# A change to a kernel

A Trainium2 kernel in raw Bass. Each change is traced through the code before it is run; then its result is given, and at the end why.

## The inputs

From the reference program:

~~~python
D_MODEL = 1024
BATCH = 1
SEQ = 256
DEPTH = 2
MEM_LEN = 256
EPS = 1e-6
SB_HEADS = 8
SB_HEAD_DIM = 64
SB_WIDTH = SB_HEADS * SB_HEAD_DIM
SB_BLOCK = 128
GLA_HEADS = 4
GLA_DK = 64
GLA_DV = 128
GLA_KW = GLA_HEADS * GLA_DK
GLA_VW = GLA_HEADS * GLA_DV
GLA_GATE_RANK = 16
GLA_GATE_TAU = 16.0
GLA_CHUNK = 64
CA_HEADS = 4
CA_HEAD_DIM = 128
CA_WIDTH = CA_HEADS * CA_HEAD_DIM
N_BRANCH = 3
IN_SPLITS = (SB_WIDTH, SB_WIDTH, SB_WIDTH, GLA_KW, GLA_KW, GLA_VW, GLA_GATE_RANK, GLA_VW, CA_WIDTH, N_BRANCH * D_MODEL)
IN_WIDTH = 3 * SB_WIDTH + 2 * GLA_KW + 2 * GLA_VW + GLA_GATE_RANK + CA_WIDTH + N_BRANCH * D_MODEL
D_FF = 2816
N_EXPERTS = 8
TOP_K = 2
D_FF_EXPERT = 3584
N_DENSE = (DEPTH + 1) // 2
N_MOE = DEPTH // 2
kernel_name = 'hybrid_sb_gla_memxattn_moe_trunk'
_drawn_inputs = setup_inputs
def setup_inputs(seed: int = 0) -> dict:
    key = jax.random.key(seed)
    ks = jax.random.split(key, 24)
    f32 = jnp.float32
    L = DEPTH
    def nrm(k, shape, fan_in):
        return jax.random.normal(k, shape, f32) * (fan_in ** -0.5)
    def gain(k, shape):
        return 1.0 + 0.1 * jax.random.normal(k, shape, f32)
    return {
        'x': jax.random.normal(ks[0], (BATCH, SEQ, D_MODEL), f32),
        'mem': jax.random.normal(ks[1], (BATCH, MEM_LEN, D_MODEL), f32),
        'mix_norm_g': gain(ks[2], (L, D_MODEL)),
        'w_in': nrm(ks[3], (L, D_MODEL, IN_WIDTH), D_MODEL),
        'sb_q_g': gain(ks[4], (L, SB_HEAD_DIM)),
        'sb_k_g': gain(ks[5], (L, SB_HEAD_DIM)),
        'gla_a_up': nrm(ks[6], (L, GLA_GATE_RANK, GLA_KW), GLA_GATE_RANK),
        'gla_a_b': 0.1 * jax.random.normal(ks[7], (L, GLA_KW), f32),
        'gla_o_g': gain(ks[8], (L, GLA_DV)),
        'ca_q_g': gain(ks[9], (L, CA_HEAD_DIM)),
        'ca_k_g': gain(ks[10], (L, CA_HEAD_DIM)),
        'mem_norm_g': gain(ks[11], (L, D_MODEL)),
        'w_mem_kv': nrm(ks[12], (L, D_MODEL, 2 * CA_WIDTH), D_MODEL),
        'w_br_sb': nrm(ks[13], (L, SB_WIDTH, D_MODEL), SB_WIDTH),
        'w_br_gla': nrm(ks[14], (L, GLA_VW, D_MODEL), GLA_VW),
        'w_br_ca': nrm(ks[15], (L, CA_WIDTH, D_MODEL), CA_WIDTH),
        'w_out': nrm(ks[16], (L, D_MODEL, D_MODEL), D_MODEL),
        'ffn_norm_g': gain(ks[17], (L, D_MODEL)),
        'ff_w_gate_up': nrm(ks[18], (N_DENSE, D_MODEL, 2 * D_FF), D_MODEL),
        'ff_w_down': nrm(ks[19], (N_DENSE, D_FF, D_MODEL), D_FF),
        'moe_w_router': nrm(ks[20], (N_MOE, D_MODEL, N_EXPERTS), D_MODEL),
        'moe_w_gate_up': nrm(ks[21], (N_MOE, N_EXPERTS, D_MODEL, 2 * D_FF_EXPERT), D_MODEL),
        'moe_w_down': nrm(ks[22], (N_MOE, N_EXPERTS, D_FF_EXPERT, D_MODEL), D_FF_EXPERT),
    }
def setup_inputs(seed=0):
    import zlib
    import numpy as np
    out = dict(_drawn_inputs(seed))
    spreads = {}
    factors = {'ca_q_g': 2.844}
    for name, (base, spread) in spreads.items():
        noise = np.random.default_rng([zlib.crc32(name.encode()), seed]).standard_normal(out[name].shape)
        drawn = base * np.exp(spread * noise) if base else spread * noise
        out[name] = __import__('jax').numpy.asarray(drawn.astype(out[name].dtype))
    for name, factor in factors.items():
        out[name] = (out[name] * factor).astype(out[name].dtype)
    return out
~~~

## The kernel

This version passes the check below. Parts that the changes do not touch are left out, as marked.

~~~python
from contextlib import ExitStack
import concourse.bass as bass
from concourse import mybir
F32 = mybir.dt.float32
F32R = mybir.dt.float32r
I32 = mybir.dt.int32
U32 = mybir.dt.uint32
ALU = mybir.AluOpType
ACT = mybir.ActivationFunctionType
AX = mybir.AxisListType
P = 128
SEQ, DM, MEM = 256, 1024, 256
NT = SEQ // P
KT = DM // P
LAYERS = 2
EPS = 1e-6
BW = 512
SB_HEADS, SB_DH = 8, 64
GLA_HEADS, GLA_DK, GLA_DV, GLA_CHUNK, GATE_RANK, GATE_TAU = 4, 64, 128, 64, 16, 16.0
CA_HEADS, CA_DH = 4, 128
BRANCHES = 3
D_FF, EXPERTS, D_EXP = 2816, 8, 3584
# ... lines 23 to 28 left out
RAW, SPLIT = 5, 5
# ... lines 30 to 33 left out
EXP_RAW, LOAD = 21, 3
# ... lines 35 to 38 left out
FF_BLOCKS = [(c, min(BW, D_FF - c)) for c in range(0, D_FF, BW)]
FF_PARTS = [FF_BLOCKS[:3], FF_BLOCKS[3:]]
FF_KT = 3 * BW // P
STEP = [(c, min(DM, D_EXP - c)) for c in range(0, D_EXP, DM)]
STEPS = len(STEP)
# ... lines 44 to 49 left out
LANE, LANES = 32, 4
OUT = DM // LANES
# ... lines 52 to 56 left out
def column(n):
    return slice(n, n + 1) if type(n) is int else bass.ds(n, 1)
def is_first(i):
    return type(i) is int and i == 0
WIDE_BLOCKS, FEW_BLOCKS = 3, 2
CAP, FEW = WIDE_BLOCKS * LANE, FEW_BLOCKS * LANE
BLOCKS_AT = (3, 2, 3, 2, 3, 3, 2)
# ... lines 64 to 66 left out
SLOTS = EXPERTS + OVER
# ... lines 68 to 73 left out
        self.slabs, self.width, self.banks, self.taker = slabs, width, banks, taker
# ... lines 75 to 85 left out
def product_table(w_in, w_mem_kv, w_br, w_out, ff_gu, ff_down):
    table = []
    def add(name, layer, kind, lhs, slabs, width, banks, taker):
# ... lines 89 to 91 left out
        p.before = [q for q in table if q.banks & banks][-3:]
# ... lines 93 to 96 left out
    turn = [0]
    def cols(name, layer, w, c, width, lhs, taker, pair=None):
# ... lines 99 to 108 left out
    def rows(name, layer, w, r, n, lhs, banks):
# ... lines 110 to 132 left out
def trunk(nc, x_in, mem_in, mix_norm_g, w_in, sb_q_g, sb_k_g, gla_a_up, gla_a_b, gla_o_g, ca_q_g,
# ... lines 134 to 138 left out
    PRE = len(flat)
# ... lines 140 to 142 left out
    with ExitStack() as ctx:
        def sb(name, shape, dt=F32):
            return ctx.enter_context(nc.sbuf_tensor(name, shape, dt))
        def sem(name):
            return ctx.enter_context(nc.semaphore(name))
        xs = sb("xs", [P, NT, DM])
# ... lines 149 to 153 left out
        nms, nrstd = sb("nms", [P, NT]), sb("nrstd", [P, NT])
        mem_rstd = sb("mem_rstd", [P, NT])
        ident = sb("ident", [P, P])
        neg_tri = sb("neg_tri", [P, P])
        neg_one = sb("neg_one", [P, P])
        rev_tri = sb("rev_tri", [P, P])
# ... lines 160 to 165 stand in the diff
                return trunk_only.enter_context(nc.sbuf_tensor(name, shape, dt))
            qT = early("qT", [P, 4, SEQ])
            kT = early("kT", [P, 4, SEQ])
# ... lines 169 to 178 left out
            gates = early("gates", [P, NT, DM])
# ... lines 180 to 189 left out
        exp_raw = sb("exp_raw", [P, EXP_RAW, EXP_SLAB])
        yf = sb("yf", [P, 2, WIDE_BLOCKS * OUT], F32R)
        hs = sb("hs", [P, WIDE_BLOCKS * STEP[0][1] // LANES])
        xf = sb("xf", [P, WIDE_BLOCKS * OUT])
        hf = sb("hf", [P, 2, WIDE_BLOCKS * STEP[0][1] // LANES])
        sel = sb("sel", [P, NT, CAP])
# ... lines 196 to 226 left out
        iota_c = rev_tri
# ... lines 228 to 233 left out
        E = EXPERTS
# ... lines 235 to 241 left out
        count, key, rank, cap, few = (sm(240 + 8 * i, E) for i in range(5))
# ... lines 243 to 245 left out
        slot_pos, slot_comb = sm(400, NT, SLOTS + 1), sm(432, NT, SLOTS + 1)
        before, excess, start_at = sm(464, E), sm(472, E), sm(480, E)
# ... lines 248 to 250 left out
        pa = ctx.enter_context(nc.psum_tensor("pa", [P, 4 * BW], F32))
        ps = ctx.enter_context(nc.psum_tensor("ps", [P, 4 * BW], F32))
        raw_ready = [sem(f"raw_ready{i}") for i in range(RAW)]
        hi_ready, lo_ready, slab_used = sem("hi_ready"), sem("lo_ready"), sem("slab_used")
        taken = {"act": sem("act_took"), "dve": sem("dve_took"), "rows": sem("tile_took")}
# ... lines 256 to 261 left out
        consts = sem("consts")
        norm_sq, norm_ms, norm_rs, norm_done = (sem(f"norm_{n}") for n in ("sq", "ms", "rs", "done"))
        turn_ready, turn_hi, turn_lo = sem("turn_ready"), sem("turn_hi"), sem("turn_lo")
        head_ms, head_rs, head_scaled, head_done = (sem(f"head_{n}") for n in (
            "ms", "rs", "scaled", "done"))
        sb_sp, sb_uu, sb_um, sb_min, sb_exp, sb_wm, sb_hi, sb_tri, sb_u_hi, sb_u_lo = (
            sem(f"sb_{n}") for n in ("softplus", "u", "u_masked", "arg", "weight", "weight_masked",
                                     "hi", "tri", "u_hi", "u_lo"))
        gla_lg, gla_la, gla_exp, gla_dec, gla_sc, gla_zero, gla_mask, gla_state, \
            gla_o, gla_scaled, gla_hi = (sem(f"gla_{n}") for n in (
                "lg", "la", "exp", "dec", "scores", "zero", "masked", "states", "o",
                "scaled", "hi"))
        ca_max, ca_exp, ca_scaled, ca_pt, ca_ptv, ca_hi = (sem(f"ca_{n}") for n in (
            "max", "exp", "scaled", "pT_act", "pT_dve", "hi"))
        branch_lo = sem("branch_lo")
        merge_step = sem("merge_step")
        ff_h, ff_hi, ff_lo = (sem(f"ff_{n}") for n in ("h", "hi", "lo"))
        act_step, dve_step, pool_step = sem("act_step"), sem("dve_step"), sem("pool_step")
        r_const, r_assign, r_gap, r_wd, r_table = (sem(f"route_{n}") for n in (
            "consts", "assigned", "gap", "weights", "table"))
# ... lines 282 to 288 stand in the diff
            "e_silu", "e_h", "e_turned", "y_ready", "scattered", "added"))
        y_hi, last_y = sem("y_hi"), sem("last_y")
        stored, tail_scattered = sem("stored"), sem("tail_scattered")
        first_ready = [sem(f"first_ready{i}") for i in range(FIRST_RAW)]
        more_ready = [sem(f"more_ready{i}") for i in range(EXP_RAW // LOAD)]
        end_ready = [sem(f"end_ready{i}") for i in range(EXP_SLABS - END)]
        def load_ready(i, j):
# ... lines 296 to 298 left out
            known = rounds * (len(BLOCKS_AT) - 1) - 1
# ... lines 300 to 304 left out
        def wait_slab(pe, i, j):
            if type(i) is int and i * EXP_SLABS + j < SINGLE:
                n = i * EXP_SLABS + j
                pe.wait_ge(first_ready[n % FIRST_RAW], 16 * (n // FIRST_RAW + 1))
            elif j >= END and type(i) is not int:
# ... lines 310 to 320 stand in the diff
            return lanes_wide(s) // LANE
        def gate_up(s, h, blocks):
            w = lanes_wide(s)
            return pa[:, 0:blocks * BW].rearrange("p (b c) -> p b c", c=BW)[:, :, h * w:(h + 1) * w]
# ... lines 325 to 409 left out
        def last_out(p):
            return p.name == "out" and p.layer == LAYERS - 1
        def first_out(p):
            return p.name == "out" and p.layer == 0
        LEFT, RIGHT = slice(0, BW), slice(BW, DM)
# ... lines 415 to 422 left out
        def residual(name, l, t):
            q = [q for q in table if q.name == name and q.layer == l][-1]
            return NT * (q.nth - 1) + t + 1
# ... lines 426 to 432 left out
        def hidden_tile(p):
            c = [q for q in table if q.name == "ff_up"].index(p)
            part = [x for x in FF_PARTS if FF_BLOCKS[c] in x][0]
            return (FF_BLOCKS[c][0] - part[0][0]) // P
        @block.sync
        def _(sp):
            sp.dma_start(hn[:, 0, :], memory_in[:, 0, :]).then_inc(first_tile[0], 16)
            sp.dma_start(gain[:, :], mem_norm_g[0].rearrange("(o d) -> o d", o=1)
                         .broadcast_to([P, DM])).then_inc(first_gain, 16)
            sp.dma_start(hn[:, 1, :], memory_in[:, 1, :]).then_inc(first_tile[1], 16)
# ... lines 443 to 450 stand in the diff
                        sp.wait_ge(branch_lo, BRANCHES + 2)
                    elif j == 4:
                        sp.wait_ge(ca_max, LAYERS)
                    elif j == 20:
                        sp.wait_ge(slab_used, branch1.end)
                    elif j == 5:
# ... lines 457 to 468 stand in the diff
                    sp.dma_start(exp_slots[j], moe_slabs[0, n // LOAD, :, n % LOAD, :])\
                        .then_inc(first_ready[n], 16)
                    yield
            def single_slabs(e, i, js):
                for j in js:
                    sp.wait_ge(slab_used, i * EXP_SLABS + (PRE + j + 1 - FIRST_RAW))
# ... lines 475 to 477 left out
            def expert_slabs(e, i, first=0):
                end = EXP_SLABS if type(i) is int else END
                for j in range(first, end, LOAD):
                    sp.wait_ge(slab_used, i * EXP_SLABS + (PRE + j + LOAD - EXP_RAW))
                    n, at = j % EXP_RAW, place(i, j)
# ... lines 483 to 486 left out
                for j in range(end, EXP_SLABS):
                    sp.wait_ge(slab_used, i * EXP_SLABS + (PRE + j + 1 - EXP_RAW))
# ... lines 489 to 492 left out
            for s, src in enumerate(flat):
                if s == 2:
                    sp.dma_start(xs[:, :, :], tokens).then_inc(x_loaded, 16)
# ... lines 496 to 501 stand in the diff
                if len(src.shape) == 3:
                    dst = dst.rearrange("p (k n) -> p k n", k=src.shape[1])
                sp.dma_start(dst, src).then_inc(raw_ready[s % RAW], 16)
                for _ in range(EARLY.get(PRE - s, 0)):
# ... lines 506 to 509 left out
            sp.wait_ge(r_table, 1)
# ... lines 511 to 525 left out
        def _(pool):
            steps = 0
            def link(ins):
                nonlocal steps
                steps += 1
                ins.then_inc(pool_step, 1)
                pool.wait_ge(pool_step, steps)
# ... lines 533 to 676 left out
            def side_work(p):
                l = p.layer
                for name in side_names(p):
                    yield name, (head_work() if name == "head" else sb_work(l) if name == "sb"
                                 else gla_work(l) if name == "gla" else ca_work(l) if name == "ca"
                                 else ff_work())
# ... lines 683 to 688 stand in the diff
                                    base=0, pattern=[[1, P]], channel_multiplier=-1))
            link(pool.iota(iota_c[:, :], pattern=[[1, P]], base=1, channel_multiplier=0,
                           allow_small_or_imprecise_dtypes=True))
# ... lines 692 to 702 left out
        def _(act):
            steps = 0
            def link(ins):
                nonlocal steps
                steps += 1
                ins.then_inc(act_step, 1)
                act.wait_ge(act_step, steps)
            def split(s):
                act.wait_ge(raw_ready[s % RAW], 16 * (s // RAW + 1))
                if s >= SPLIT:
                    act.wait_ge(slab_used, s - SPLIT + 1)
# ... lines 714 to 724 left out
            visits = 0
            def visit():
                nonlocal visits
# ... lines 728 to 735 stand in the diff
                nonlocal turns
                turns += 1
                act.wait_ge(turn_ready, turns)
# ... lines 739 to 757 left out
            def x_norm(l):
# ... lines 759 to 762 left out
                for t in range(NT):
                    if l > 0:
                        act.wait_ge(taken["rows"], residual("ff_down", l - 1, t))
                    square(xs, t)
            def x_turn(l):
                yield
                yield
                for t in range(NT):
                    turned(xt1, ps, t)
# ... lines 772 to 778 stand in the diff
                    .then_inc(route_act, 1)
            def edge(p, at):
                if (p.name, at) == ("branch2", "tile1"):
                    turned(xt0, ps, 0)
                elif (p.name, at) == ("out", "first") or (p is first_gate and at == "first"):
# ... lines 784 to 790 stand in the diff
                    route_left(0, 1)
                    act.preload_act_table_set("exp_and_others")
                    route_left(1, 2)
            def bank(p, t):
# ... lines 795 to 798 left out
            def product(p, side, finish):
# ... lines 800 to 805 left out
                act.wait_ge(slab_used, p.end)
# ... lines 807 to 822 left out
                if p.name == "gla_a":
                    at = min(p.banks) * BW
# ... lines 825 to 883 left out
            def gla_work(l):
# ... lines 885 to 912 left out
                for par in range(2):
                    src = ps[:, par * BW:(par + 1) * BW].rearrange("p (b t d) -> p t b d", b=2, t=NT)
# ... lines 915 to 928 left out
            def ca_work(l):
# ... lines 930 to 933 left out
                for a in range(NT * CA_HEADS):
                    if a == CA_HEADS:
                        yield
                    ins = act.activation(probs[:, a, :], ps[:, a * MEM:(a + 1) * MEM], ACT.Exp,
                                         bias=ms[:, a:a + 1], scale=CA_DH ** -0.5,
                                         accum_out=rstd[:, a:a + 1])
# ... lines 940 to 964 left out
            def side_work(p):
                l = p.layer
                for name in side_names(p):
                    yield name, (head_work() if name == "head" else sb_work(l) if name == "sb"
                                 else gla_work(l) if name == "gla" else ca_work(l) if name == "ca"
                                 else ff_work(p.width, hidden_tile(p)))
            in_order(side_work, product, {"start": start, "memory": memory, "x_norm": x_norm,
                                          "x_turn": x_turn, "ffn_tokens": ffn_norm})
            act.wait_ge(taken["rows"], residual("out", LAYERS - 1, 1))
            square(xs, 1)
            act.wait_ge(r_gap, 1)
            act.activation(wd, wd, ACT.Exp).then_inc(r_wd, 1)
            act.preload_act_table_set("silu_and_others")
            def output(n, blocks):
                act.wait_ge(slab_used, n * EXP_SLABS + PRE)
                act.activation(yf[:, 0, 0:blocks * OUT], ps[:, 0:blocks * OUT], ACT.Copy)\
                    .then_inc(y_hi, 1)
            def expert(i, blocks, blocks_ago, blocks_next):
# ... lines 983 to 985 left out
                for s in range(STEPS):
                    used += GU[s]
                    act.wait_ge(slab_used, used)
                    if s > 0 or not is_first(i):
                        act.wait_ge(e_turned, i * STEPS + s)
# ... lines 991 to 1004 left out
        def _(dve):
            steps = 0
            def link(ins):
                nonlocal steps
                steps += 1
                ins.then_inc(dve_step, 1)
                dve.wait_ge(dve_step, steps)
# ... lines 1012 to 1044 left out
            turns = 0
# ... lines 1046 to 1128 left out
            def take(p, t):
# ... lines 1130 to 1132 left out
                    dve.wait_ge(tile_done, tiles_done)
                elif not last_out(p):
                    dve.wait_ge(slab_used, p.end)
# ... lines 1136 to 1150 stand in the diff
                    link(dve.tensor_tensor(xs[:, t, LEFT], pa[:, t * DM:t * DM + BW],
                                           xs[:, t, LEFT], ALU.add))
                    route_gain(p.layer, t, LEFT)
                    dve.tensor_tensor(xs[:, t, RIGHT], pa[:, t * DM + BW:(t + 1) * DM],
                                      xs[:, t, RIGHT], ALU.add).then_inc(taken["rows"], 1)
                    dve.wait_ge(taken["rows"], count)
                    route_gain(p.layer, t, RIGHT)
                    return
                if p.name in ("out", "ff_down"):
                    dve.tensor_tensor(xs[:, t, :], pa[:, t * DM:(t + 1) * DM], xs[:, t, :], ALU.add)\
                        .then_inc(taken["rows"], 1)
                    dve.wait_ge(taken["rows"], count)
                    return
                b = int(p.name[-1])
                dve.wait_ge(taken["act"], acts_before(p))
                dst = hn if b == 0 else gates
                dve.tensor_tensor(dst[:, t, :], pa[:, t * DM:(t + 1) * DM], gates[:, t, :], ALU.mult)\
                    .then_inc(taken["rows"], 1)
                dve.wait_ge(taken["rows"], count)
# ... lines 1170 to 1267 left out
            def gla_work(l):
# ... lines 1269 to 1327 left out
                for t in range(NT):
                    cols = slice(t * P, (t + 1) * P)
# ... lines 1330 to 1374 left out
            def ff_work(width, k0):
# ... lines 1376 to 1379 left out
                for t in range(NT):
                    cols = slice(t * P, (t + 1) * P)
# ... lines 1382 to 1413 left out
            dve.tensor_tensor(assign, pick1, pick2, ALU.add).then_inc(r_assign, 1)
# ... lines 1415 to 1417 left out
            link(dve.scalar_tensor_tensor(out=pos, in0=pa[:, BW:BW + NT * E]
                                          .rearrange("p (t e) -> p t e", t=NT), scalar=1.0,
                                          in1=assign, op0=ALU.add, op1=ALU.mult))
            for t in range(NT):
                dve.tensor_scalar(sel[:, t, :], iota_c[:, 0:CAP], pos[:, t, 0:1], None,
                                  ALU.is_equal).then_inc(sel_ready, 1)
# ... lines 1424 to 1433 stand in the diff
            dve.tensor_tensor(wd, wd, nrstd[:, :], ALU.mult).then_inc(r_gap, 1)
            def slot_tables():
                dve.sem_inc(added, NT)
# ... lines 1437 to 1486 left out
                for t in range(NT):
                    link(dve.tensor_tensor(mtmp, mk, pos[:, t:t + 1, :].broadcast_to(every_slot),
                                           ALU.mult))
                    link(dve.tensor_reduce(slot_pos[:, t, 0:SLOTS], mtmp, AX.X, ALU.add))
                    link(dve.tensor_tensor(slot_pos[:, t, E:SLOTS], slot_pos[:, t, E:SLOTS], base,
                                           ALU.subtract))
                    link(dve.tensor_tensor(mtmp, mk, comb[:, t:t + 1, :].broadcast_to(every_slot),
# ... lines 1494 to 1499 stand in the diff
            by_lane = ps[:, :].rearrange("p (g t c) -> p g t c", g=LANES, t=NT)
            xs_lane = xs[:, :, :].rearrange("p t (g c) -> p t g c", g=LANES)
# ... lines 1502 to 1508 left out
            def choose(i, blocks):
                dve.wait_ge(selt_turned, i + 1)
                for b in range(blocks):
                    ins = dve.tensor_scalar(selT[:, b, :], ps[:, DM:DM + SEQ], row_no[:, b:b + 1],
# ... lines 1513 to 1521 stand in the diff
                                  yf[:, 0, 0:blocks * OUT].bitcast(F32), ALU.subtract)\
                    .then_inc(y_ready, 1)
            def expert(i, blocks, blocks_ago, blocks_next):
                used = i * EXP_SLABS + PRE
                if not is_first(i):
                    output_lo(i, blocks_ago)
                for s in range(STEPS):
# ... lines 1529 to 1531 left out
                    dve.wait_ge(slab_used, used)
                    dve.wait_ge(e_silu, i * STEPS + (s + 1))
                    dve.tensor_tensor(hidden_rows(s, blocks), gate_up(s, 1, blocks),
                                      hidden_rows(s, blocks), ALU.mult).then_inc(e_h, 1)
                    dve.wait_ge(e_h, i * STEPS + (s + 1))
# ... lines 1537 to 1560 left out
        def _(pe):
# ... lines 1562 to 1569 left out
            def turn_tokens(normed, banks, t, first=False):
# ... lines 1571 to 1576 left out
                src = start_x[t] if first else hn[:, t, :]
# ... lines 1578 to 1607 left out
            def turn_weighted(t):
# ... lines 1609 to 1612 left out
                pe.wait_ge(route_h, 2 * (t + 1))
                for k in range(KT):
                    ins = pe.transpose(ps[:, t * DM + k * P:t * DM + (k + 1) * P],
                                       hn[:, t, k * P:(k + 1) * P], ident[:, :])
# ... lines 1617 to 1634 stand in the diff
                ins.then_inc(route_logit, 1)
            def merged_turn(l, t):
                pe.wait_ge(merge_step, NT * (BRANCHES * (l + 1) - 1) + t + 1)
# ... lines 1638 to 1642 left out
            def product(p, side, finish):
                if p.name.startswith("branch"):
                    pe.wait_ge(branch_lo, BRANCHES * p.layer + int(p.name[-1]) + 1)
# ... lines 1646 to 1649 left out
                def ready(tiles):
                    if p.kind == "cols":
                        banks = {b + t for t in tiles}
                    else:
                        banks = {b + 2 * t + c for t in tiles for c in range(2)}
# ... lines 1655 to 1663 left out
                def multiply(n, tiles):
# ... lines 1665 to 1676 left out
                    for kk in range(per):
                        k = n * per + kk
                        for t in tiles:
                            hi, lo = (lhs[:, h, k, t * P:(t + 1) * P] for h in range(2))
                            for c in range(0, p.width, BW):
                                w = min(BW, p.width - c)
                                at = kk * p.width + c
# ... lines 1684 to 1690 left out
                def multiply_halves(group, t):
                    for c in range(2):
                        for i, n in enumerate(group):
                            s = p.first + n
                            hi, lo = (lhs[:, h, n, t * P:(t + 1) * P] for h in range(2))
                            at = slice(c * BW, (c + 1) * BW)
                            ins = passes(pa[:, t * DM + c * BW:t * DM + (c + 1) * BW], hi, lo,
                                         w_hi[:, s % SPLIT, at], w_lo[:, s % SPLIT, at],
                                         False, n == kts - 1)
# ... lines 1700 to 1709 stand in the diff
                            ready(range(NT))
                        multiply(group[0], range(NT)).then_inc(slab_used, 1)
                        side()
                        continue
                    for t in range(NT):
# ... lines 1715 to 1721 left out
                        for i, n in enumerate(group):
                            ins = multiply(n, [t])
                            last = n == group[-1]
                            if t == NT - 1:
                                ins.then_inc(slab_used, 1)
# ... lines 1727 to 1797 left out
            def gla_work(l):
# ... lines 1799 to 1827 left out
                for b in range(2):
                    for t in range(NT):
                        for h in range(2):
                            r = slice(h * GLA_DK, (h + 1) * GLA_DK)
                            cols = slice(t * P, (t + 1) * P)
                            at = (2 + h) * BW + (b * NT + t) * P
                            mm(ps[:, at:at + P], kiT[r, b, cols], qdT[r, b, cols],
                               b == 0 and t == 0, True)
                for c in range(3):
                    t, r = c // 2, slice((c % 2) * GLA_CHUNK, (c % 2 + 1) * GLA_CHUNK)
                    for b in range(2):
                        for h in range(2):
                            head = 2 * b + h
                            at = (c % 2) * BW + (c // 2) * 256 + b * GLA_DV
# ... lines 1842 to 1851 left out
                for b in range(2):
                    for t in range(NT):
                        for h in range(2):
                            head, at = 2 * b + h, h * BW + (b * NT + t) * P
                            mm(ps[:, at:at + P], scT[:, h * 4 + b * NT + t, :],
                               gv[:, t, head * GLA_DV:(head + 1) * GLA_DV], b == 0 and t == 0, False)
                for b in range(2):
                    for c in range(1, 4):
                        for h in range(2):
                            r = slice(h * GLA_DK, (h + 1) * GLA_DK)
                            o = slice((c % 2) * GLA_CHUNK, (c % 2 + 1) * GLA_CHUNK)
                            at = h * BW + (b * NT + c // 2) * P
# ... lines 1864 to 1878 left out
            def ca_work(l):
# ... lines 1880 to 1882 left out
                for t in range(NT):
                    for h in range(CA_HEADS):
                        at = (t * CA_HEADS + h) * MEM
# ... lines 1886 to 1895 left out
                for m in range(NT):
                    for t in range(NT):
                        for h in range(CA_HEADS):
                            at = m * 2 * BW + h * SEQ + t * P
# ... lines 1900 to 1925 left out
            def side_work(p):
                l = p.layer
                for name in side_names(p):
                    yield name, (head_work() if name == "head" else sb_work(l) if name == "sb"
                                 else gla_work(l) if name == "gla" else ca_work(l) if name == "ca"
                                 else ff_work(p.width))
# ... lines 1932 to 1938 stand in the diff
            mm(pa[:, BW:BW + NT * E], utri[:, :], assign.rearrange("p t e -> p (t e)"), True, False)
            mm(pa[:, BW + E:BW + 2 * E], ones[:, :], assign[:, 0, :], False, True)\
                .then_inc(route_pos, 1)
            mm(pa[:, 3 * BW:3 * BW + E], ones[:, :], assign[:, 0, :], True, False)
# ... lines 1943 to 1958 stand in the diff
                pe.wait_ge(selt_ready, n)
                pe.wait_ge(y_ready, n)
# ... lines 1961 to 1979 left out
            def turn_choice(i):
                if not is_first(i):
                    pe.wait_ge(added, i * NT + NT)
                pe.wait_ge(pos_ready, i + 1)
# ... lines 1984 to 1987 left out
            def expert(i, blocks, blocks_ago, blocks_next):
                j = 0
                def gate_and_up(s, part):
# ... lines 1991 to 2001 stand in the diff
                                             xf[:, (b * KT + k) * LANE:(b * KT + k + 1) * LANE],
                                             exp_slots[place(i, j)][:, c:c + w],
                                             k == 0, k == KT - 1)
                        ins.then_inc(slab_used, 1)
                        j += 1
                def down(s, part):
                    nonlocal j
                    pe.wait_ge(e_turned, i * STEPS + (s + 1))
                    chunks = hidden_chunks(s)
                    n = EXP_SLAB // DM
                    for q in part:
                        wait_slab(pe, i, j)
                        for kk in range(n):
                            k = q * n + kk
                            for b in range(blocks):
                                for g in range(LANES):
                                    c = kk * DM + g * OUT
                                    ins = mm(lane(ps, g)[:, b * OUT:(b + 1) * OUT],
                                             hf[:, s % 2, (b * chunks + k) * LANE:
                                                (b * chunks + k + 1) * LANE],
                                             exp_slots[place(i, j)][:, c:c + OUT],
                                             s == 0 and k == 0 and b * OUT % BW == 0,
# ... lines 2024 to 2033 stand in the diff
                gate_and_up(1, range(2))
                if not is_first(i):
                    turn_choice(i)
# ... lines 2037 to 2043 stand in the diff
                    gate_and_up(s, range(GU[s]))
                    if s < STEPS - 1:
                        down(s - 1, range(DN[s - 1]))
                down(STEPS - 2, range(DN[STEPS - 2]))
# ... lines 2048 to 2055 left out
            pe.wait_ge(x_ready, banks_before(slots + 1))
            pe.wait_ge(selt_ready, slots)
            pe.wait_ge(last_y, 1)
            for t, bank in enumerate((ps, pa)):
                scatter_last(t, bank).then_inc(tail_scattered, 1)
# ... lines 2061 to 2063 left out
def expert_slabs_in_order(gate_up, down):
# ... lines 2065 to 2079 left out
    def rows_of_down(s):
        c, w = STEP[s]
        rows = down[:, c:c + w].reshape(EXPERTS, LANES, w // P, LANE, DM)
# ... lines 2083 to 2109 left out
~~~

## The check

Each version is built for the chip and then run in the instruction-level simulator with its race detector on. The run must end, and the outputs must be finite and agree with the reference within bounds. A version can fail by a data race, a semaphore race, a deadlock, NaN or inf, wrong values, a read of memory that it has not written, or a refusal by the build. The simulator fills memory that was never written with NaN and refuses most reads of bytes that still belong to an earlier tile.

## Change 1, to the kernel above

~~~diff
--- before.py
+++ after.py
@@ -160,6 +160,7 @@
         slot_i = sb("slot_i", [1, 1 + EXPERTS + OVER], I32)
         topu = sb("topu", [P, NT, EXPERTS], U32)
         route_w = sb("route_w", [P, KT, EXPERTS])
+        route_g = sb("route_g", [P, KT])
         hn = sb("hn", [P, NT, DM])
         with ExitStack() as trunk_only:
             def early(name, shape, dt=F32):
@@ -282,7 +283,7 @@
         route_loaded, route_h, route_turned, route_act, route_dve, route_logit, route_pos, \
             route_count = (sem(f"route_{n}") for n in (
                 "w_loaded", "h", "turned", "x_act", "x_dve", "logits", "positions", "counts"))
-        sel_ready = sem("sel_ready")
+        sel_ready, route_sum, route_folded = sem("sel_ready"), sem("route_sum"), sem("route_folded")
         gathered, x_ready, pos_ready, selt_turned, selt_ready = (sem(n) for n in (
             "gathered", "x_ready", "pos_ready", "selt_turned", "selt_ready"))
         e_silu, e_h, e_turned, y_ready, scattered, added = (sem(n) for n in (
@@ -310,11 +311,16 @@
                 pe.wait_ge(end_ready[j - END], i * 16 + 16 * (1 - len(BLOCKS_AT)))
             elif j % LOAD == 0:
                 pe.wait_ge(more_ready[j % EXP_RAW // LOAD], load_ready(i, j))
-        def token_banks(blocks):
-            return [range(b, min(b + 2, blocks)) for b in range(0, blocks, 2)]
+        def token_banks(i, blocks):
+            return [range(b, min(b + (1 if is_first(i) else 2), blocks))
+                    for b in range(0, blocks, 1 if is_first(i) else 2)]
+        def token_column(i, b):
+            if is_first(i):
+                return (b + 1) * BW
+            return DM + (BW if type(i) is int and i == 1 else 0) + b * OUT
         def banks_before(i):
             known = min(i, len(BLOCKS_AT)) if type(i) is int else len(BLOCKS_AT)
-            return sum(len(token_banks(b)) for b in BLOCKS_AT[:known]) + (i - known)
+            return sum(len(token_banks(n, b)) for n, b in enumerate(BLOCKS_AT[:known])) + (i - known)
         def lanes_wide(s):
             return STEP[s][1] // LANES
         def hidden_chunks(s):
@@ -443,8 +449,10 @@
             EARLY = {24: 1, 20: 1, 16: 1, 15: 1, 13: 1, 12: 1, 10: 1, 4: 1, 3: 1, 2: 1, 1: 2}
             branch1 = [p for p in table if p.name == "branch1"][-1]
             last_gate = [p for p in table if p.name == "gate1"][-1]
+            def after_last(*turn):
+                return max(s + 1 for s in range(PRE - RAW, PRE) if s % RAW in turn)
             def first_slabs():
-                for j in (21, 0, 1, 2, 3, 4, 20, 5, 6, 7, 17, 18, 9, 10, 11, 12, 13, 14, 15, 8, 16, 19):
+                for j in (21, 0, 1, 2, 3, 4, 20, 5, 6, 7, 17, 18, 8, 9, 10, 13, 11, 14, 12, 15, 16, 19):
                     if j == 0:
                         sp.wait_ge(branch_lo, BRANCHES + 1)
                     elif j == 1:
@@ -457,12 +465,26 @@
                         sp.wait_ge(branch_lo, BRANCHES + 3)
                     elif j == 17:
                         sp.wait_ge(slab_used, last_gate.end)
+                    elif j == 8:
+                        sp.wait_ge(merge_step, NT * BRANCHES * LAYERS)
                     elif j == 9:
-                        sp.wait_ge(lo_ready, PRE)
+                        sp.wait_ge(lo_ready, after_last(0, 1))
+                    elif j == 10:
+                        sp.wait_ge(lo_ready, after_last(2, 3))
+                    elif j == 13:
+                        sp.wait_ge(slab_used, after_last(3, 4))
                     elif j == 11:
-                        sp.wait_ge(slab_used, PRE)
-                    elif j == 8:
-                        sp.wait_ge(norm_done, NT * 3 * LAYERS)
+                        sp.wait_ge(lo_ready, after_last(4))
+                        sp.wait_ge(slab_used, after_last(0))
+                    elif j == 14:
+                        sp.wait_ge(slab_used, after_last(0, 1))
+                    elif j == 12:
+                        sp.wait_ge(slab_used, after_last(1, 2))
+                    elif j == 15:
+                        sp.wait_ge(slab_used, after_last(2, 3))
+                    elif j == 16:
+                        sp.wait_ge(slab_used, after_last(4))
+                        sp.wait_ge(route_h, 2 * NT + 4)
                     elif j == 19:
                         sp.wait_ge(route_logit, NT)
                     n = (PLACES.index(j) - TURN) % FIRST_RAW
@@ -496,6 +518,10 @@
                 if s == 8 * RAW:
                     sp.dma_start(route_w[:, :, :], moe_router[0].rearrange("(k p) n -> p k n", p=P))\
                         .then_inc(route_loaded, 16)
+                    with nc.allow_non_contiguous_dma(reason="1024 numbers, once"):
+                        sp.dma_start(route_g[:, :],
+                                     ffn_norm_g[LAYERS - 1].rearrange("(k p) -> p k", p=P))\
+                            .then_inc(route_loaded, 16)
                 if s >= RAW:
                     sp.wait_ge(lo_ready, s - RAW + 1)
                 dst = raw_slot(s)[:, 0:sizes[s]]
@@ -683,6 +709,10 @@
             in_order(side_work, product, {"start": start, "memory": memory, "x_norm": x_norm,
                                           "x_turn": x_turn, "ffn_tokens": ffn_norm})
             pool.wait_ge(turn_ready, NT * (TURNS * LAYERS - 1))
+            pool.wait_ge(route_loaded, 32)
+            pool.tensor_tensor(route_w[:, :, :], route_w[:, :, :],
+                               route_g[:, :].unsqueeze(2).broadcast_to([P, KT, E]), ALU.mult)\
+                .then_inc(route_folded, 1)
             link(pool.memset(ones[:, :], 1.0))
             link(pool.memset(utri[:, :], 1.0))
             link(pool.affine_select(out=utri[:, :], in_=utri[:, :], compare_op=ALU.is_gt, fill=0.0,
@@ -728,8 +758,13 @@
                 visits += 1
                 act.wait_ge(side_ready, visits)
                 return visits
-            def square(src, t):
-                act.activation(gates[:, t, :], src[:, t, :], ACT.Square, accum_out=nms[:, t:t + 1])\
+            def square(src, t, last=False):
+                if last and t == 0:
+                    act.wait_ge(turn_lo, turns)
+                elif last:
+                    act.wait_ge(route_dve, 1)
+                dump = ps[:, (1 - t) * DM:(2 - t) * DM] if last else gates[:, t, :]
+                act.activation(dump, src[:, t, :], ACT.Square, accum_out=nms[:, t:t + 1])\
                     .then_inc(norm_sq, 1)
             turns = 0
             def turned(dst, banks, t):
@@ -772,7 +807,7 @@
                 yield
             def ffn_norm(l):
                 act.wait_ge(taken["rows"], residual("out", l, 1))
-                square(xs, 1)
+                square(xs, 1, l == LAYERS - 1)
             def route_left(t, turns):
                 act.wait_ge(route_turned, turns)
                 act.activation(route_x[:, t, LEFT_K, :], turned_half(t, LEFT), ACT.Copy)\
@@ -784,7 +819,7 @@
                     turned(xt0, ps, 1)
                 elif (p.name, at) == ("out", "tile0"):
                     act.wait_ge(taken["rows"], residual("out", p.layer, 0))
-                    square(xs, 0)
+                    square(xs, 0, last_out(p))
                 elif first_out(p) and at == "tile1":
                     turned(xt0, ps, 0)
                 elif last_out(p) and at == "tile1":
@@ -1136,15 +1171,17 @@
                 count = NT * (p.nth - 1) + t + 1
                 if last_out(p) and t == NT - 1:
                     dve.wait_ge(left_done, 1)
-                    link(dve.tensor_tensor(xs[:, t, LEFT], pa[:, t * DM:t * DM + BW],
-                                           xs[:, t, LEFT], ALU.add))
+                    dve.tensor_tensor(xs[:, t, LEFT], pa[:, t * DM:t * DM + BW],
+                                      xs[:, t, LEFT], ALU.add).then_inc(route_sum, 1)
+                    dve.wait_ge(route_sum, 1)
                     route_gain(p.layer, t, LEFT)
                     route_right(0, 1)
                     route_scale(0, 1)
                     dve.wait_ge(slab_used, p.end)
                     dve.tensor_tensor(xs[:, t, RIGHT], pa[:, t * DM + BW:(t + 1) * DM],
-                                      xs[:, t, RIGHT], ALU.add).then_inc(taken["rows"], 1)
-                    dve.wait_ge(taken["rows"], count)
+                                      xs[:, t, RIGHT], ALU.add).then_inc(route_sum, 1)
+                    dve.wait_ge(route_sum, 2)
+                    dve.sem_inc(taken["rows"], 1)
                     route_gain(p.layer, t, RIGHT)
                     return
                 if p.name == "out" and t == NT - 1:
@@ -1424,10 +1461,11 @@
             dve.wait_ge(route_count, 1)
             link(dve.tensor_copy(count, pa[:, 3 * BW:3 * BW + E]))
             def turn_tokens(i, blocks):
-                for n, part in enumerate(token_banks(blocks)):
-                    cols = slice(part[0] * OUT, (part[-1] + 1) * OUT)
+                for n, part in enumerate(token_banks(i, blocks)):
+                    at, w = token_column(i, part[0]), len(part) * OUT
                     dve.wait_ge(gathered, banks_before(i) + (n + 1))
-                    dve.transpose(xf[:, cols], ps[:, DM:2 * DM][:, cols]).then_inc(x_ready, 1)
+                    dve.transpose(xf[:, part[0] * OUT:part[0] * OUT + w], ps[:, at:at + w])\
+                        .then_inc(x_ready, 1)
             turn_tokens(0, blocks_of(0))
             link(dve.memset(slot_pos, 0.0))
             link(dve.tensor_tensor(wd.unsqueeze(2), top[:, :, 1:2], top[:, :, 0:1], ALU.subtract))
@@ -1494,6 +1532,12 @@
                                            ALU.mult))
                     link(dve.tensor_reduce(slot_comb[:, t, 1:1 + SLOTS], mtmp, AX.X, ALU.add))
                 name_positions(0)
+                dve.wait_ge(pos_ready, 1)
+                name_tokens(1)
+            def name_tokens(i):
+                for t in range(NT):
+                    dve.tensor_scalar(sel[:, t, :], iota_c[:, 0:CAP], slot_pos[:, t, column(i)],
+                                      None, ALU.is_equal).then_inc(sel_ready, 1)
             def name_positions(i):
                 dve.tensor_copy(pos_now.unsqueeze(2), slot_pos[:, :, column(i)])\
                     .then_inc(pos_ready, 1)
@@ -1513,9 +1557,8 @@
                                             None, ALU.is_equal)
                 ins.then_inc(selt_ready, 1)
                 name_positions(i + 1)
-                for t in range(NT):
-                    dve.tensor_scalar(sel[:, t, :], iota_c[:, 0:CAP], slot_pos[:, t, column(i + 1)],
-                                      None, ALU.is_equal).then_inc(sel_ready, 1)
+                if not is_first(i):
+                    name_tokens(i + 1)
             def output_lo(n, blocks):
                 dve.wait_ge(y_hi, n)
                 dve.tensor_tensor(yf[:, 1, 0:blocks * OUT], ps[:, 0:blocks * OUT],
@@ -1617,18 +1660,20 @@
                 ins.then_inc(turn_ready, 1)
                 turns += 1
             def route_turn(t, k_half, parts):
-                pe.wait_ge(route_h, parts)
                 if t == 0:
+                    pe.wait_ge(taken["rows"], residual("out", LAYERS - 1, 0))
                     pe.wait_ge(turn_lo, turns)
+                else:
+                    pe.wait_ge(route_sum, parts)
                 for k in range(*k_half):
                     ins = pe.transpose(ps[:, t * DM + k * P:t * DM + (k + 1) * P],
-                                       hn[:, t, k * P:(k + 1) * P], ident[:, :])
+                                       xs[:, t, k * P:(k + 1) * P], ident[:, :])
                 ins.then_inc(route_turned, 1)
             def route_scores(t):
                 for half, evacuated in enumerate((route_act, route_dve)):
                     pe.wait_ge(evacuated, t + 1)
                     if t == 0:
-                        pe.wait_ge(route_loaded, 16)
+                        pe.wait_ge(route_folded, 1)
                     for k in range(half * KT // 2, (half + 1) * KT // 2):
                         ins = pe.matmul(pa[:, t * DM:t * DM + E], route_x[:, t, k, :],
                                         route_w[:, k, :], start=k == 0, stop=k == KT - 1)
@@ -1700,10 +1745,11 @@
                             if c == 1:
                                 ins.then_inc(slab_used, 1)
                             if (c, i) == (1, 1):
-                                route_turn(1, (0, KT // 2), 2 * NT + 3)
+                                pe.wait_ge(norm_sq, NT * 3 * LAYERS - 1)
+                                route_turn(1, (0, KT // 2), 1)
                         if c == 0:
                             ins.then_inc(left_done, 1)
-                            route_turn(0, (0, KT), 2 * NT + 2)
+                            route_turn(0, (0, KT), 0)
                 for g, group in enumerate(p.groups):
                     if g not in p.by_tile:
                         if g == 0:
@@ -1932,7 +1978,7 @@
             in_order(side_work, product, {"start": start, "memory": memory, "x_norm": x_norm,
                                           "x_turn": x_turn, "ffn_tokens": ffn_norm})
             route_scores(0)
-            route_turn(1, (KT // 2, KT), 2 * NT + 4)
+            route_turn(1, (KT // 2, KT), 2)
             route_scores(1)
             idle_turns(3, 3)
             pe.wait_ge(r_assign, 1)
@@ -1943,16 +1989,18 @@
             mm(pa[:, 3 * BW:3 * BW + E], ones[:, :], assign[:, 1, :], False, True)\
                 .then_inc(route_count, 1)
             def gather(n, blocks):
-                pe.wait_ge(sel_ready, (n + 1) * NT)
+                ends = [part[-1] for part in token_banks(n, blocks)]
                 for b in range(blocks):
-                    at = DM + b * OUT
+                    at = token_column(n, b)
                     for t in range(NT):
+                        if b == 0:
+                            pe.wait_ge(sel_ready, n * NT + (t + 1))
                         for g in range(LANES):
                             ins = mm(lane(ps, g)[:, at:at + OUT],
                                      sel[:, t, b * LANE:(b + 1) * LANE],
                                      hn[:, t, g * OUT:(g + 1) * OUT],
                                      at % BW == 0 and t == 0, t == NT - 1)
-                    if b % 2 or b == blocks - 1:
+                    if b in ends:
                         ins.then_inc(gathered, 1)
             gather(0, blocks_of(0))
             def scatter_slot(n, blocks):
@@ -1991,11 +2039,15 @@
                     nonlocal j
                     w = 2 * lanes_wide(s)
                     n = KT // GU[s]
+                    banks = token_banks(i, blocks)
                     for q in part:
                         wait_slab(pe, i, j)
                         for kk in range(n):
                             k = q * n + kk
                             for b in range(blocks):
+                                for m, bank in enumerate(banks):
+                                    if s == 0 and k == 0 and b == bank[0]:
+                                        pe.wait_ge(x_ready, banks_before(i) + (m + 1))
                                 for g in range(LANES):
                                     c = kk * LANES * w + g * w
                                     ins = mm(lane(pa, g)[:, b * BW:b * BW + w],
@@ -2024,10 +2076,10 @@
                                              s == STEPS - 1 and k == HT_END - 1)
                         ins.then_inc(slab_used, 1)
                         j += 1
-                pe.wait_ge(x_ready, banks_before(i + 1))
                 gate_and_up(0, range(GU[0]))
                 if is_first(i):
                     turn_choice(i)
+                    gather(1, blocks_next)
                 else:
                     scatter_slot(i, blocks_ago)
                 pe.wait_ge(e_h, i * STEPS + 1)
@@ -2037,7 +2089,7 @@
                 gate_and_up(1, range(2, 8))
                 down(0, range(DN[0]))
                 for s in range(2, STEPS):
-                    if s == STEPS - 1:
+                    if s == STEPS - 1 and not is_first(i):
                         pe.wait_ge(selt_ready, i + 1)
                         gather(i + 1, blocks_next)
                     pe.wait_ge(e_h, i * STEPS + s)
~~~

### Trace

1. The diff, in order.
- New SBUF tile `route_g` [P, KT], 32 bytes per partition. New semaphores `route_sum`, `route_folded`.
- `token_banks(i, blocks)` and `token_column`: slot 0 uses one `ps` bank per block, slot 1 starts at `DM + BW`, later slots at `DM`.
- `first_slabs`: new order and waits for the preloaded expert slabs. Slab 8 moves from `norm_done` to `merge_step`.
- sync: `route_g` DMA on `route_loaded`.
- Pool: multiplies `route_w` by `route_g`, increments `route_folded`.
- ScalarE: `square` gets `last`, with its dump in `ps` instead of `gates`. `ffn_norm` and the tile0 edge pass it.
- VectorE `take`: `route_sum` around the two halves of the last tile, `sem_inc` of `taken["rows"]`.
- VectorE: `turn_tokens`, `name_tokens`, `choose`.
- TensorE: `route_turn` reads `xs`; `route_scores` waits on `route_folded`; `gather`, `x_ready` waits per bank, `gather(1)` moved early.

2. Router weights. Two DMAs increment `route_loaded` by 16 each, and Pool waits for 32, the full sum, so both have landed. `route_g` is read only after that. Pool touches SBUF only: `route_w` in place, `route_g` broadcast over E. TensorE reads `route_w` after `route_folded` 1. Logits become (x·g)·W folded as x·(g·W), with `xs` transposed instead of `hn`. The old path also transposed a gain-only value. This closes on `pool.wait_ge(route_loaded, 32)`.

3. `xs` into transposes. For t=0, `residual("out", 1, 0)` on `taken["rows"]` covers the write of `xs[:, 0, :]`. For t=1, left half waits `route_sum` 1 and right half waits 2. VectorE writes LEFT with inc 1, then RIGHT with inc 2, and each increment is attached to its own instruction. `taken["rows"]` is bumped after VectorE waited `route_sum` 2, so ScalarE and others see a finished tile. Closed.

4. The `ps` dumps. t=0 dumps in `ps[:, DM:2*DM]`, banks 2 and 3, after `turn_lo` reached `turns`. TensorE's `route_turn(0)` writes banks 0 and 1, so no bank is shared. `route_turn(1)` writes banks 2 and 3 after `norm_sq >= NT * 3 * LAYERS - 1` = 11. Squares per layer are 2 memory, 2 x and 2 ffn, so 12 in all; number 11 is the t=0 square of the last norm. Closed for t=0. ScalarE writes fp32 to PSUM, which the Trainium skill's PSUM page allows.

5. Who makes square number 12, t=1 of layer 1? There are two candidates. `ffn_norm(l)` now has `square(xs, 1, l == LAYERS - 1)`. After `in_order`, ScalarE has, outside every hunk:
`act.wait_ge(taken["rows"], residual("out", LAYERS - 1, 1))`
`square(xs, 1)`
If `ffn_norm(1)` ran too, the squares would be 13, not the 12 counted in step 4. The explicit call is therefore the layer 1 one. It passes no `last`, so `dump = gates[:, t, :]`: square 12 still writes `gates[:, 1, :]`, 4 KiB per partition. The branch `act.wait_ge(route_dve, 1)` is never reached.

6. Does anything else now write those bytes? `gates` is made with `early`, under `trunk_only`, and `exp_raw` is made afterwards, so the expert slots lie over the trunk buffers. The exact addresses are left out. The waits show the layout: slab 9 waits for split slots 0,1 of the raw weights, 10 for 2,3, 11 for raw 4 and high part 0, 12 for high 1,2, 13 for 3,4, 14 and 15 for the low part, 16 for low 4. Two 4 KiB weight slots per 8 KiB slab fits. Slot 8 then is the 8 KiB just before the raw weights. `gates` is NT·DM·4 = 8192 bytes.

7. What protected slot 8? Before: `norm_done >= NT * 3 * LAYERS` = 12, which follows both final squares. Now: `merge_step >= NT * BRANCHES * LAYERS` = 12, the last merge, the last ordinary use of `gates`. This agrees with slot 8 holding `gates`, and with the aim of moving the square dumps to `ps`. Removing the norm wait is sound only if no later square writes `gates`.

8. Timeline. The sixth layer 1 merge finishes and `merge_step` is 12. The `out` product of layer 1 still has to run after it. Sync issues the slab 8 DMA once its earlier waits are met, among them `last_gate.end` for 17 and this one. Square 12 waits for `taken["rows"]` of `out` tile 1, which comes after the last product. ScalarE has no wait on `first_ready` before it, and the DMA no wait on `norm_sq` or `norm_done`. So the slab 8 DMA write and the ScalarE write of `gates[:, 1, :]` are unordered. If the square lands last, expert weights are overwritten by squares.

9. Could a later slab's wait help? Slabs 16 and 19 wait on `route_h` and `route_logit`, but they are issued after 8 and order nothing for it. It stays open.

10. Token path, slot 0: 3 blocks go to columns 512, 1024, 1536, banks 1, 2, 3; `gathered` reaches 3, `banks_before(1)` = 3. The first gate/up pass waits `x_ready` 1, 2, 3 at blocks 0, 1, 2, before `turn_choice(0)` writes `ps` bank 2 and `gather(1)` writes bank 3 (DM+BW, 2 blocks, 512 columns). `down` into banks 0 and 1 comes later. Closed.

11. `sel`: slot 0 gives `sel_ready` 2, `name_tokens(1)` gives 3 and 4, and `gather(1)` waits 1·2+1 = 3 and 4. `name_tokens(1)` overwrites `sel` after `turn_tokens(0)` saw `gathered` 3, so TensorE has read it. `choose(0)` skips a repeat, and `choose(1)` makes slot 2's. `slot_pos` is written under `link` or ended by `pos_ready` 1. Counts agree.

12. Weighing. Steps 2, 3, 4, 10 and 11 close. Steps 5 to 8 leave one fault: the last square still dumps in `gates[:, 1, :]`, while slab 8 is no longer held for it. The missing ordering holds on every schedule, and the detector should name it before any comparison of values. The overlap itself rests on the waits, since the address lines are omitted. The forecast is a data race between the slab DMA and the ScalarE write.

Verdict before the run: it fails with a data race (chance of passing: 13 in 100).

### Result

The version failed with a data race.

~~~text
RaceCondition: Single-core race (core 0)
WRITE(gates) without proper synchronization with prior op WRITE(exp_raw) that updates first_ready9 to 16, but this WRITE only waited on first_ready9 >= 0. The prior op is SDMA packets on HWDGE queue of SP (qSPDynamicHW) engines 0,1,2,3,4,5,6,7,8,9,10,11,12,13,14,15 (#246 on engine 0).
Prior Instruction I-528 :  SP DMACopy wait:S[merge_step]>=12 out=[dt.float32@exp_raw_set+16384:[[43008, 128], [1, 2048]]] in=[dt.float32@in_moe_slabs_set+2359296:[[6144, 128], [1, 2048]]] queue=qSPDynamicHW mode=Copy oob_is_err=True cce_op=AluOpType.bypass single_packet=False ant_dge_precooked=True  update:S[first_ready9]+=16
Current Instruction I-2781 : ACT Activation wait:S[tile_took]>=20 out=[dt.float32@gates_set+1024:[[2048, 128], [1, 1024]], dt.float32@nms_set+1:[[2, 128], [1, 1]]] in=[dt.float32@xs_set+1024:[[2048, 128], [1, 1024]], 0, 1, 0] func=ActivationFunctionType.Square  update:S[norm_sq]++1
~~~

## Trying a fix

Steps 5 to 8 found it: I-2781, waiting tile_took>=20, is the closing `square(xs, 1)` without `last`; its dump meets I-528, slab 8, released at merge_step>=12. The repair must pass `True`, moving the dump to `ps`; restoring the norm wait would undo the early load.

~~~diff
--- before.py
+++ after.py
@@ -1007,5 +1007,5 @@
                                           "x_turn": x_turn, "ffn_tokens": ffn_norm})
             act.wait_ge(taken["rows"], residual("out", LAYERS - 1, 1))
-            square(xs, 1)
+            square(xs, 1, True)
             act.wait_ge(r_gap, 1)
             act.activation(wd, wd, ACT.Exp).then_inc(r_wd, 1)
~~~

Square 12 now dumps in `ps` banks 0 and 1 after `route_dve` 1, leaving slab 8 alone. VectorE reaches `route_right(0, 1)` before finishing the awaited tile, so no cycle appears; `norm_sq` keeps its count. The risk is bank 1, which `gather(0)` later writes: its order likely rests on the omitted norm and `route_scale` work before `sel_ready`. Another early slab may hide a second race, but passing is likelier. Chance of passing: 85 in 100.

The patched version failed with a data race.

~~~text
RaceCondition: Single-core race (core 0)
WRITE(ps) without proper synchronization with prior op READ(ps) which is Activation instruction #454, but this WRITE is only synchronized with Activation instructions through #453.
Prior Instruction I-2776 : ACT Activation wait:S[route_turned]>=1 out=[dt.float32@exp_raw_set+38912:[[43008, 128], [1, 512]]] in=[dt.float32@ps_set:[[2048, 128], [1, 512]], 0, 1, 0] func=ActivationFunctionType.Copy  update:S[route_x_act]++1
Current Instruction I-2782 : ACT Activation wait:S[route_x_dve]>=1 out=[dt.float32@ps_set:[[2048, 128], [1, 1024]], dt.float32@nms_set+1:[[2, 128], [1, 1]]] in=[dt.float32@xs_set+1024:[[2048, 128], [1, 1024]], 0, 1, 0] func=ActivationFunctionType.Square  update:S[norm_sq]++1
~~~

### A second try, on top of the first

The first fault is gone: I-2782 now dumps in `ps`, and a second fault that the `gates` dump hid shows. I-2776 is `route_left(0, 1)`, a ScalarE read of `ps` columns 0 to 511 that raises route_x_act. I-2782 writes columns 0 to 1023 of the same bank pair and waits only for route_x_dve, VectorE's reading. Both run on ScalarE, but the message counts ScalarE as synchronized only through #453, while the read is #454: issue order is not accepted as completion. The `elif last:` branch of `square`, never reached before, lacks that wait. It must also wait for `route_act`. Each of the two `route_left` calls increments it once and precedes the last square, so a wait for 2 covers the read and leaves no uncounted increment.

~~~diff
--- before.py
+++ after.py
@@ -764,4 +764,5 @@
                 elif last:
                     act.wait_ge(route_dve, 1)
+                    act.wait_ge(route_act, 2)
                 dump = ps[:, (1 - t) * DM:(2 - t) * DM] if last else gates[:, t, :]
                 act.activation(dump, src[:, t, :], ACT.Square, accum_out=nms[:, t:t + 1])\
~~~

Both readers of banks 0 and 1 have now finished before the last square: VectorE through `route_dve` 1, ScalarE through `route_act` 2. Both `route_act` increments come from earlier ScalarE instructions, fed by turns that need no later square, so no cycle appears. The remaining risk is a later TensorE write of bank 1 by `gather(0)`, whose ordering after square 12 likely rests on omitted lines, or another early slab. Passing is likelier. Chance of passing: 86 in 100.

The patched version passed the check.

The pass confirms both parts together: the dump leaves `gates`, and the wait orders it after ScalarE's own read; the patched version was not run on a chip. The patch cures the fault and keeps the early release of slab 8. A `route_act` of 1 would cover the read; 2 also waits for `route_left(1, 2)`, which reads bank 2. What the forecasts say of the order between square 12 and `gather(0)` rests on left-out lines.

## Why change 1 failed

The deciding rule, which rests on the Trainium skill's DMA page, is that semaphores order a DMA against an engine's access to the same bytes when the issuing engine waits, directly or through other engines' signals, for that access before it issues the DMA, or when the accessing engine waits, directly or in the same way, for the DMA's full completion count. Before the change, `norm_done` at NT * 3 * LAYERS held the slab 8 DMA behind the last norm.

The second fault follows another rule: the check does not take issue order between two ScalarE activations as completion, so a write over `ps` columns that the same engine has just read must be ordered after that read's completion, here by a wait on the read's semaphore. Before the change no final square wrote `ps`, so none was needed.

A chip could be harmed by the first fault (not run): a square landing after the DMA overwrites the expert weights in slot 8 that the matmuls read.

The trace in hindsight. The forecast was right. Step 5 decided it, with steps 7 and 8. Steps 5 and 6 rest partly on left-out lines: step 5 infers by counting 12 squares that `ffn_norm` skips the last layer, and step 6 infers from the waits that slot 8 lies over `gates`. The first message settles that overlap. Step 5 also noted that the branch with `route_dve` is never reached; the trace did not ask whether that wait would be enough once it was, and the first try showed that it was not. The patched version keeps the rest of the change as it was, so its pass agrees with what steps 2, 3, 4, 10 and 11 closed.

To carry over. When a change releases a buffer earlier because its last scratch writes were redirected by a new flag, list every call that makes such a write, including calls outside the diff, and check that each passes the flag. Then check the new target's waits against every earlier reader of it, the writing engine's own reads included.
